# A change to a kernel

A Trainium2 kernel in raw Bass. Each change is traced through the code before it is run; then its result is given, and at the end why.

## The inputs

From the reference program:

~~~python
D_MODEL = 1024
BATCH = 1
SEQ = 512
DEPTH = 2
CHUNK = 64
HEAD_DIM = 64
NORM_EPS = 1e-6
D_FF = 2816
A_HEADS = 4
A_LEFT_CHUNKS = 8
A_REL_PAST = 128
A_REL_SIZE = CHUNK + A_REL_PAST
B_HEADS = 4
B_CONV = 4
C_Q_HEADS = 8
C_KV_HEADS = 2
C_WINDOW = 128
C_WINDOW_CHUNKS = C_WINDOW // CHUNK
ROPE_THETA = 10000.0
N_BRANCH = 3
N_ADA = 9
A_W = A_HEADS * HEAD_DIM
B_W = B_HEADS * HEAD_DIM
C_QW = C_Q_HEADS * HEAD_DIM
C_KVW = C_KV_HEADS * HEAD_DIM
IN_SIZES = (A_W, A_W, A_W, 3 * B_W, B_W, B_HEADS, B_HEADS, C_QW, C_KVW, C_KVW, N_BRANCH * D_MODEL)
IN_TOTAL = 3 * A_W + 4 * B_W + 2 * B_HEADS + C_QW + 2 * C_KVW + N_BRANCH * D_MODEL
F32 = jnp.float32
kernel_name = 'hybrid_chunk_causal_encoder_block'
_drawn_inputs = setup_inputs
def setup_inputs(seed: int = 0) -> dict:
    key = jax.random.key(seed)
    ks = jax.random.split(key, 24)
    def nrm(k, shape, scale):
        return jax.random.normal(k, shape, jnp.float32) * scale
    def gain(k, shape):
        return 1.0 + 0.05 * jax.random.normal(k, shape, jnp.float32)
    dt = jnp.exp(jax.random.uniform(ks[12], (DEPTH, B_HEADS), jnp.float32, math.log(1e-3), math.log(1e-1)))
    return {
        'x': nrm(ks[0], (BATCH, SEQ, D_MODEL), 1.0),
        'c': nrm(ks[1], (BATCH, D_MODEL), 1.0),
        'ada_w': nrm(ks[2], (DEPTH, D_MODEL, N_ADA * D_MODEL), 0.5 * D_MODEL ** -0.5),
        'ada_b': nrm(ks[3], (DEPTH, N_ADA * D_MODEL), 0.1),
        'ffn1_norm_g': gain(ks[4], (DEPTH, D_MODEL)),
        'ffn1_w_in': nrm(ks[5], (DEPTH, D_MODEL, 2 * D_FF), D_MODEL ** -0.5),
        'ffn1_w_out': nrm(ks[6], (DEPTH, D_FF, D_MODEL), D_FF ** -0.5),
        'mix_norm_g': gain(ks[7], (DEPTH, D_MODEL)),
        'mix_w_in': nrm(ks[8], (DEPTH, D_MODEL, IN_TOTAL), D_MODEL ** -0.5),
        'a_rel_bias': nrm(ks[9], (DEPTH, A_HEADS, A_REL_SIZE), 0.5),
        'b_conv_w': nrm(ks[10], (DEPTH, B_CONV, 3 * B_W), B_CONV ** -0.5),
        'b_a_log': jnp.log(jax.random.uniform(ks[11], (DEPTH, B_HEADS), jnp.float32, 1.0, 16.0)),
        'b_dt_bias': dt + jnp.log(-jnp.expm1(-dt)),
        'b_norm_g': gain(ks[13], (DEPTH, HEAD_DIM)),
        'c_sinks': nrm(ks[14], (DEPTH, C_Q_HEADS), 1.0),
        'w_up_a': nrm(ks[15], (DEPTH, A_W, D_MODEL), A_W ** -0.5),
        'w_up_b': nrm(ks[16], (DEPTH, B_W, D_MODEL), B_W ** -0.5),
        'w_up_c': nrm(ks[17], (DEPTH, C_QW, D_MODEL), C_QW ** -0.5),
        'mix_w_out': nrm(ks[18], (DEPTH, D_MODEL, D_MODEL), D_MODEL ** -0.5),
        'ffn2_norm_g': gain(ks[19], (DEPTH, D_MODEL)),
        'ffn2_w_in': nrm(ks[20], (DEPTH, D_MODEL, 2 * D_FF), D_MODEL ** -0.5),
        'ffn2_w_out': nrm(ks[21], (DEPTH, D_FF, D_MODEL), D_FF ** -0.5),
        'final_norm_g': gain(ks[22], (D_MODEL,)),
    }
def setup_inputs(seed=0):
    import zlib
    import numpy as np
    out = dict(_drawn_inputs(seed))
    spreads = {}
    factors = {'ffn1_norm_g': 5.019,
     'mix_norm_g': 3.318,
     'a_rel_bias': 3.478,
     'b_norm_g': 6.765,
     'c_sinks': 46.651,
     'ffn2_norm_g': 5.062}
    for name, (base, spread) in spreads.items():
        noise = np.random.default_rng([zlib.crc32(name.encode()), seed]).standard_normal(out[name].shape)
        drawn = base * np.exp(spread * noise) if base else spread * noise
        out[name] = jnp.asarray(drawn.astype(out[name].dtype))
    for name, factor in factors.items():
        out[name] = (out[name] * factor).astype(out[name].dtype)
    return out
~~~

## The kernel

This version passes the check below. Parts that the changes do not touch are left out, as marked.

~~~python
from contextlib import ExitStack
import numpy as np
import concourse.bass as bass
from concourse import mybir
F32 = mybir.dt.float32
F32R = mybir.dt.float32r
ALU = mybir.AluOpType
ACT = mybir.ActivationFunctionType
AX = mybir.AxisListType
P = 128
D_MODEL, SEQ, DEPTH = 1024, 512, 2
CHUNK, HEAD = 64, 64
# ... lines 13 to 15 left out
TT = SEQ // P
NCH = SEQ // CHUNK
# ... lines 18 to 29 left out
NEG = -1e30
assert 2 * (sum(F_HALF) * P) == 2 * D_FF and U_OUT + 8 == 2 * SUB
HEAD_OF_SLOT = (0, 2, 1, 3)
HALVES_IN_TURN = (0, 2, 1, 3)
# ... lines 34 to 46 left out
    def __init__(self, sem, per_layer, credit=0):
        self.sem, self.per_layer, self.credit = sem, per_layer, credit
    def at(self, layer, n):
        return layer * self.per_layer + (n + self.credit)
def encoder_kernel(nc, a, out):
    ctx = ExitStack()
    with ctx:
        base = [16512]
        def place(name, shape, dt, at=None):
            size = 4 * int(np.prod(shape[1:]))
            size = (size + 31) // 32 * 32
            off = base[0] if at is None else at
            if at is None:
                base[0] += size
            return nc.alloc_sbuf_tensor_at(name, shape, dt, offset=off)
        A0 = base[0]
        base[0] += 65536
        x = place("x", [P, KD, SEQ], F32)
        uh = place("uh", [P, KD, SEQ], F32R)
        ul = place("ul", [P, KD, SEQ], F32R)
# ... lines 67 to 83 left out
        ident = place("ident", [P, P], F32)
# ... lines 85 to 88 left out
        tri = place("tri", [P, P], F32)
        same_chunk = place("same_chunk", [P, P], F32)
        tri_c = place("tri_c", [P, CHUNK], F32)
        later_c = place("later_c", [P, CHUNK], F32)
        ident_c = place("ident_c", [P, CHUNK], F32)
# ... lines 94 to 101 left out
        conv_w = place("conv_w", [P, 6, 4], F32)
        small = place("small", [P, 32], F32)
# ... lines 104 to 113 stand in the diff
        sq = place("sq", [P, 2, SEQ], F32)
        first_t = [gate_hold[:, :], ssq[:, :], sq[:, 0, :], sq[:, 1, :]]
        h32 = place("h32", [P, 2, SEQ], F32, A0 + 57344)
        silu_s = place("silu_s", [P, 2, SEQ], F32, A0 + 61440)
# ... lines 118 to 124 left out
        bp = place("bp", [P, 8, SEQ], F32, W0)
        intra = place("intra", [P, TT, 4, CHUNK], F32, W0 + 16384)
# ... lines 127 to 130 left out
        st = place("st", [P, NCH + 1, 2, HEAD], F32, A0 + 12288)
        v_beta = place("v_beta", [P, 2, 4, HEAD], F32, A0 + 17408)
        Tm = place("Tm", [P, 8, CHUNK], F32, A0 + 26624)
        Um = place("Um", [P, 8, CHUNK], F32, A0 + 28672)
# ... lines 135 to 141 stand in the diff
        g_in = [[place(f"g_in{q}{b}", [P, SEQ], F32, tails[3 * q + b]) for b in range(3)] for q in range(2)]
        xn = [place(f"xn{d}", [P, SEQ], F32, tails[d]) for d in range(KD)]
        lT = [place("lT0", [P, 8, CHUNK], F32, A0 + 24576), place("lT1", [P, 8, CHUNK], F32, tails[6])]
        dcy = place("dcy", [P, 8, CHUNK], F32, tails[7])
# ... lines 146 to 148 left out
        sco = place("sco", [P, 8, 2 * P], F32, W0 + 16384)
        pT = place("pT", [P, TT, SEQ], F32, W0 + 24576)
# ... lines 151 to 156 stand in the diff
        arrived = [sig(f"arrived{j}", 16 * UNITS // RAW) for j in range(RAW)]
        hi_ready = sig("hi_ready", UNITS, RAW)
# ... lines 159 to 172 left out
        layer_in = sig("layer_in", 16 * 5)
# ... lines 174 to 201 left out
        in_done = sig("in_done", 44, 4)
        ab_mm = sig("ab_mm", 1)
        ab_copied = sig("ab_copied", 1)
# ... lines 205 to 213 left out
        l2_inv = sig("l2_inv", 4)
        qk_done = sig("qk_done", 4)
# ... lines 216 to 230 stand in the diff
        ct_done = sig("ct_done", 12)
        u_done = sig("u_done", 12)
# ... lines 233 to 361 left out
        def _(e):
            e.wait_ge(arrived[3].sem, 16)
            for t, src in ((tri, "tri"), (same_chunk, "same_chunk"), (tri_c, "tri_c"), (later_c, "later_c"), (ident_c, "ident_c"),
                           (cos, "cos"),
                           (sin, "sin"), (c_mask, "c_mask"), (a_mask, "a_mask")):
                e.dma_start(t[:, :], a[src]).then_inc(tables_in.sem, 16)
# ... lines 368 to 371 left out
            def load_rotated(l, i):
                e.wait_ge(in_done.sem, in_done.at(l, M_C + i + 1))
                if i < 2:
                    e.wait_ge(l2_mm.sem, l2_mm.at(l, i + 3))
                else:
                    e.wait_ge(rope_done.sem, rope_done.at(l, i - 1))
# ... lines 378 to 389 stand in the diff
                    for j in range(2):
                        load_unit(l, i, j, l * -ADA_LAYER + 2 * i + (ADA_LAYER - ADA_MAIN + j))
        @block.tensor
        def _(e):
# ... lines 394 to 524 left out
            def mixing(l):
                def proj(m):
                    e.wait_ge(in_done.sem, l * 44 + (m + 1))
                    unit(l, l * UNITS + (MIX + m), m, KD, m % 4, uh, ul)
                at_quarter = [0]
                def gates(quarters):
                    for _ in range(quarters):
# ... lines 532 to 534 left out
                        if part == 0:
# ... lines 536 to 539 left out
                            else:
                                e.wait_ge(in_done.sem, in_done.at(l, m if g >= 17 else m - 1))
                        unit(l, l * UNITS + (MIX + m), m, KD, gate_bank(g), uh, ul,
                             ks=range(2 * part, 2 * part + 2))
                def proj_a(i, ks=range(KD)):
                    if ks[0] == 0:
                        e.wait_ge(in_done.sem, in_done.at(l, M_A + i))
                    unit(l, l * UNITS + (MIX + M_A + i), M_A + i, KD, 7, uh, ul, ks=ks)
                e.wait_ge(in_done.sem, l * 44 + 2)
                first_units(l, l * UNITS + MIX, (0, 1), 1)
                e.wait_ge(in_done.sem, in_done.at(l, -1))
# ... lines 551 to 621 stand in the diff
                                for par, c in QUARTERS_IN_TURN:
                                    r = halves[par]
                                    c0 = (2 * q + tp) * P + c * CHUNK
                                    o0 = (4 * x2 + 2 * tp + pair) * CHUNK
                                    mm = e.matmul(PS[halves[c], 2 + par, o0:o0 + CHUNK], bp[r, 2 + pair, c0:c0 + CHUNK],
                                                  bp[r, (2 if x2 == 0 else 0) + pair, c0:c0 + CHUNK],
# ... lines 628 to 637 stand in the diff
                def squares(bank, lhs, rhs):
                    for ts in range(8):
                        for h in range(2):
                            r, o = halves[h], halves[h if rhs is None else 1 - h]
# ... lines 642 to 654 left out
                def updates(lv):
                    for ts in range(8):
                        for h in range(2):
                            mm = half_square(6, Ym[lv], Um, lv, 1, ts, h, False)
                        if lv < LEVELS - 1:
# ... lines 660 to 668 stand in the diff
                    if q:
                        gates(2)
                    for lv in range(LEVELS):
                        g = LEVELS * q + lv
                        e.wait_ge(ct_done.sem, ct_done.at(l, g + 1))
                        if lv == 0:
# ... lines 675 to 692 stand in the diff
                        if lv > 0:
# ... lines 694 to 700 left out
                    e.wait_ge(tok_done.sem, tok_done.at(l, 2 * (q + 1)))
# ... lines 702 to 704 left out
                    for tp in range(2):
                        for pair in range(2):
                            for c, par in QUARTERS_IN_TURN:
                                r, ts = halves[1 - c], 4 * tp + 2 * par + pair
# ... lines 709 to 715 left out
                for n in range(NCH):
# ... lines 717 to 720 left out
                    for s in HALVES_IN_TURN:
                        par, pair = s // 2, s % 2
# ... lines 723 to 729 left out
                    for s in HALVES_IN_TURN:
                        par, pair = s // 2, s % 2
# ... lines 732 to 736 left out
                for t in range(TT):
                    for pair in range(2):
                        o0 = (TT * pair + t) * CHUNK
                        for c, par in QUARTERS_IN_TURN:
                            ts = 2 * par + pair
                            mm = e.matmul(PS[halves[par], 6 + c, o0:o0 + CHUNK], u_val[halves[c], t, ts, :],
                                          intra[halves[c], t, ts, :], start=t == 0 and pair == 0, stop=True,
                                     skip_group_check=True)
                mm.then_inc(intra_mm.sem, 1)
                e.wait_ge(intra_mm.sem, intra_mm.at(l, 1))
                for n in range(NCH):
                    for s in HALVES_IN_TURN:
                        par, pair = s // 2, s % 2
                        r = halves[par]
                        o0 = (TT * pair + n // 2) * CHUNK
                        mm = e.matmul(PS[r, 6 + n % 2, o0:o0 + CHUNK], st[r, n, pair, :],
                                      bp[r, pair, n * CHUNK:(n + 1) * CHUNK], start=False, stop=True,
                                      skip_group_check=True)
# ... lines 755 to 930 left out
        def _(e):
# ... lines 932 to 965 left out
            def ffn(l, s, first, last):
                base_f = 22 * (s // 2)
                for half, F in enumerate(F_HALF):
                    f0 = base_f + F_HALF[0] * half
                    def use_in(i, j):
# ... lines 971 to 980 left out
                        else:
                            e.wait_ge(h_done.sem, f + 3)
                            dst = hh[:, bass.ds(2 * i + j // 2, 1), :].rearrange("p a n -> p (a n)")
# ... lines 984 to 1001 left out
            def mixing(l):
# ... lines 1003 to 1020 left out
                def gate_step(g):
# ... lines 1022 to 1028 left out
                    e.activation(hold[:, :], PS[:, gate_bank(g), :], ACT.Copy).then_inc(in_done.sem, 1)
                    if g >= 17:
                        ahead(MIX + m)
                    e.wait_ge(in_done.sem, in_done.at(l, m + 1))
                    e.dma_start(gates_dram[g], hold[:, :]).then_inc(gate_out[g % 2].sem, 16)
                def ab_nonlinear():
                    e.wait_ge(ab_v.sem, ab_v.at(l, 2))
                    e.activation(sc[:, 80:96], sc[:, 64:80], ACT.Abs).then_inc(ab_a.sem, 1)
                    e.wait_ge(ab_a.sem, ab_a.at(l, 1))
                    e.activation(sc[:, 96:112], sc[:, 80:96], ACT.Exp, scale=-1.0).then_inc(ab_a.sem, 1)
                    e.activation(sc[:, 224:228], small[:, 4:8], ACT.Exp).then_inc(ab_a.sem, 1)
                    e.wait_ge(ab_a.sem, ab_a.at(l, 2))
                    e.activation(sc[:, 112:128], sc[:, 96:112], ACT.Ln, bias=eps[:, 1:2]).then_inc(ab_a.sem, 1)
# ... lines 1042 to 1050 stand in the diff
                        e.activation(bp[:, m - 2, :], t_buf[:, m % 2, :], ACT.Silu).then_inc(conv_silu.sem, 1)
                    if 8 <= m <= 11:
# ... lines 1053 to 1056 left out
                        e.activation(sq[:, i % 2, :], bp[:, i, :], ACT.Square).then_inc(l2_sq.sem, 1)
                    if 9 <= m <= 12:
                        i = m - 9
                        if i >= 2:
                            e.wait_ge(qk_done.sem, qk_done.at(l, i - 1))
# ... lines 1062 to 1080 stand in the diff
                        if lv >= 1:
                            e.wait_ge(y_mm.sem, y_mm.at(l, g + 1))
                            e.activation(half_columns(Ym[lv], lv, 0), half_bank(5, lv), ACT.Copy)\
# ... lines 1084 to 1090 left out
                    for c in range(2):
                        by_chunk = wT[:, :, 2 * P * q:2 * P * (q + 1)].rearrange("p a (t c n) -> p c t a n", t=2, c=2)
                        last = e.activation(by_chunk[:, c, :, :, :], PS[:, 6 + c, 0:4 * CHUNK]
                                            .rearrange("p (t a n) -> p t a n", t=2, a=2), ACT.Copy)
                    last.then_inc(uw_done.sem, 1)
# ... lines 1096 to 1098 left out
                for c in range(2):
                    by_chunk = bp[:, 4:6, :].rearrange("p a n -> p (a n)").rearrange("p (u c n) -> p c u n", c=2, n=CHUNK)
                    last = e.activation(by_chunk[:, c, :, :], PS[:, 6 + c, :].rearrange("p (u n) -> p u n", n=CHUNK), ACT.Copy)
                last.then_inc(o_done.sem, 1)
# ... lines 1103 to 1163 left out
                for t in range(TT):
                    w = (t + 1) * P
                    e.wait_ge(negmax_done.sem, negmax_done.at(l, 4 + t + 1))
                    for h in range(4):
                        sh = sco[:, 2 * h:2 * h + 2, :].rearrange("p a n -> p (a n)")
                        last = e.activation(sh[:, 0:w], sh[:, 0:w], ACT.Exp, bias=mx[:, 16 + h:17 + h],
# ... lines 1170 to 1182 left out
                def sigmoids(d):
                    e.wait_ge(gate_back[d % 2].sem, gate_back[d % 2].at(l, 48 * (d // 2 + 1)))
                    for b in range(3):
                        last = e.activation(g_in[d % 2][b][:, :], g_in[d % 2][b][:, :], ACT.Sigmoid)
# ... lines 1187 to 1245 left out
        def _(e):
# ... lines 1247 to 1378 left out
            def mixing(l):
                def ahead(n):
                    split(l, (n + 2) // 4, 0, (n + 2) % 4, KD)
                def ab_decay():
                    e.wait_ge(ab_a.sem, ab_a.at(l, 4))
                    STT(out=sc[:, 192:208], in0=sc[:, 64:80], scalar=0.0, in1=sc[:, 112:128], op0=ALU.max, op1=ALU.add)\
                        .then_inc(ab_v.sem, 1)
                    e.wait_ge(ab_v.sem, ab_v.at(l, 3))
                    STT(out=by_t(0), in0=by_t(192), scalar=-1.0,
                        in1=sc[:, 224:228].unsqueeze(1).broadcast_to([P, TT, 4]), op0=ALU.mult, op1=ALU.mult)\
                        .then_inc(ab_v.sem, 1)
# ... lines 1390 to 1397 stand in the diff
                        e.reciprocal(h32[:, i % 2, :], h32[:, i % 2, :]).then_inc(l2_inv.sem, 1)
# ... lines 1399 to 1410 stand in the diff
                        ahead(MIX + m)
                    if m < 6:
                        e.wait_ge(in_done.sem, in_done.at(l, m + 1))
# ... lines 1414 to 1422 left out
                    if m == 6:
                        TTo(a_bias[:, :, :], a_bias[:, :, :], a_mask[:, :].unsqueeze(1).broadcast_to([P, 4, 2 * P]),
                            ALU.add).then_inc(bias_masked.sem, 1)
# ... lines 1426 to 1435 stand in the diff
                        TTo(by_t(64), sc[:, 32:64].rearrange("p (t s) -> p t s", t=TT)[:, :, 0:4],
                            small[:, 0:4].unsqueeze(1).broadcast_to([P, TT, 4]), ALU.add).then_inc(ab_v.sem, 1)
# ... lines 1438 to 1444 stand in the diff
                tiles = lambda v: v[:, :, :].rearrange("p (t s) n -> p t s n", t=2)
# ... lines 1446 to 1476 stand in the diff
                    tp = t % 2
                    for r, o in ACROSS:
                        TTo(slots(v_beta[o, tp, :, :]), heads(PS[r, 4, 256:512]), per_head(16 + 4 * t, r), ALU.mult)
                        TTo(slots(k_beta[o, tp, :, :]), heads(PS[r, 4, 0:256]), per_head(192 + 4 * t, r), ALU.mult)
                    TTo(slots(k_dec[:, t, :, :]), heads(PS[:, 4, 0:256]), per_head(160 + 4 * t), ALU.mult)\
                        .then_inc(tok_done.sem, 1)
                def rope(i):
                    e.wait_ge(rot_in[i % 2].sem, rot_in[i % 2].at(l, 64 * (i // 2 + 1)))
                    TTo(sq[:, i % 2, :], sq[:, i % 2, :], sin[:, :], ALU.mult).then_inc(rot_step.sem, 1)
# ... lines 1486 to 1495 stand in the diff
                        g = LEVELS * q + lv
# ... lines 1497 to 1500 left out
                        TTo(cT[:, :, :], lT[q][:, :, :], by_s(level_mask[:, lv, :]), ALU.mult).then_inc(ct_done.sem, 1)
# ... lines 1502 to 1505 left out
                    for r, o in ACROSS:
# ... lines 1507 to 1512 stand in the diff
                            e.wait_ge(y_mm.sem, y_mm.at(l, g + 1))
                            TTo(Tm[:, :, :], by_s(ident_c[:, :]), ps8(7), ALU.subtract).then_inc(tm_done.sem, 1)
# ... lines 1515 to 1520 left out
                        if lv >= 1:
                            e.wait_ge(z_mm.sem, z_mm.at(l, 5 * q + lv))
                            if lv < LEVELS - 1:
                                first = half_columns(Tm, lv, 0)
                                TTo(first, first, half_bank(7, lv), ALU.subtract).then_inc(tm_done.sem, 1)
                            e.wait_ge(u_done.sem, u_done.at(l, g))
                            second = half_columns(Um, lv, 1)
                            TTo(second, second, half_bank(6, lv), ALU.subtract).then_inc(u_done.sem, 1)
# ... lines 1529 to 1532 left out
                        if q + 1 < PAIRS:
# ... lines 1534 to 1539 stand in the diff
                e.memset(st[:, 0, :, :], 0.0).then_inc(st_zero.sem, 1)
                e.wait_ge(uw_done.sem, uw_done.at(l, PAIRS))
                e.wait_ge(qe_done.sem, qe_done.at(l, PAIRS))
                e.wait_ge(st_zero.sem, st_zero.at(l, 1))
                for n in range(NCH):
                    t, pb = n // 2, 64 * (n % 2)
                    e.wait_ge(ws_mm.sem, ws_mm.at(l, n + 1))
                    for par in range(2):
                        v = u_val[pb:pb + 64, t, 2 * par:2 * par + 2, :]
                        last = TTo(v, v, PS[pb:pb + 64, 2 + par, 0:2 * HEAD].rearrange("p (a n) -> p a n", a=2),
                                   ALU.subtract)
                    last.then_inc(vnew_done.sem, 1)
                    e.wait_ge(kv_mm.sem, kv_mm.at(l, n + 1))
# ... lines 1553 to 1559 stand in the diff
                        ahead(MIX + gate_unit(11 + n // 2))
                ahead(MIX + gate_unit(15))
                ahead(MIX + gate_unit(16))
                def normalised(i):
# ... lines 1564 to 1569 left out
                    e.wait_ge(in_done.sem, in_done.at(l, 7 + i))
                    TTo(bp[:, 4 + i, :], bp[:, 4 + i, :], bp[:, 6 + i, :], ALU.mult).then_inc(on_step.sem, 1)
                def normalised_lo(i):
                    e.wait_ge(ob_hi.sem, ob_hi.at(l, i + 1))
                    TTo(ol[:, 2 + i, :], bp[:, 4 + i, :], oh[:, 2 + i, :], ALU.subtract).then_inc(ob_lo.sem, 1)
                def score_maxima_c(t):
                    e.wait_ge(s_mm.sem, s_mm.at(l, t + 1))
                    scores = PS[:, 2 * (t % 2):2 * (t % 2) + 2, :].rearrange("p b (c n) -> p (b c) n", c=4)
                    if t == 0:
                        STT(out=sco[:, :, 0:P], in0=scores, scalar=HEAD ** -0.5,
                            in1=c_mask[:, :].unsqueeze(1).broadcast_to([P, 8, P]),
                            op0=ALU.mult, op1=ALU.add).then_inc(bias_done.sem, 1)
# ... lines 1582 to 1659 left out
                for d in range(KD):
# ... lines 1661 to 1664 left out
                    for b in (2, 1):
                        e.wait_ge(up_part.sem, up_part.at(l, 2 * d + 3 - b))
                        last = TTo(up_m[:, b, :], g_in[d % 2][b][:, :], PS[:, 3 * (d % 2) + b, :], ALU.mult)
# ... lines 1668 to 1753 left out
def _layout(i):
# ... lines 1755 to 1802 left out
    o["ones_mean"] = np.full((P, P), 1.0 / D_MODEL, f32)
    o["eps"] = np.stack([np.full(P, EPS, f32), np.ones(P, f32), np.zeros(P, f32)], 1)
    o["tri"] = (same & (q <= c)).astype(f32)
# ... lines 1806 to 1812 stand in the diff
    o["cos"] = np.tile(np.cos(ang).astype(f32), (4, 1))
    o["sin"] = np.concatenate([np.sin(-ang), np.sin(ang)] * 2).astype(f32)
# ... lines 1815 to 1832 left out
~~~

## The check

Each version is built for the chip and then run in the instruction-level simulator with its race detector on. The run must end, and the outputs must be finite and agree with the reference within bounds. A version can fail by a data race, a semaphore race, a deadlock, NaN or inf, wrong values, a read of memory that it has not written, or a refusal by the build. The simulator fills memory that was never written with NaN and refuses most reads of bytes that still belong to an earlier tile. The race detector takes semaphore waits and drains, with what follows from them, as order. Queue order serves between TensorE's matmuls and transposes, except in the row-tile case below; on another engine it does not order a compute instruction's write after an earlier compute instruction's read, whatever the distance. It also counts as data races, when nothing orders them, two engines on one PSUM bank and 32-partition quadrant, reads included; two matmuls from different row tiles of one tiling mode into one bank and quadrant; and two Pool instructions in which different Q7 cores both read or both write the same 16 partitions, the cores being counted from each operand's start partition. A wait on an engine's compute instruction covers its earlier compute instructions. Most reads of SBUF or PSUM bytes last written under another tensor's name are refused, padding included.

## Change 1, to the kernel above

~~~diff
--- before.py
+++ after.py
@@ -104,10 +104,11 @@
         ab_w = place("ab_w", [P, KD, 32], F32)
         sc = place("sc", [P, 256], F32)
         mx = place("mx", [P, 64], F32)
-        egl = place("egl", [P, TT, 2, 2], F32)
+        egl = place("egl", [P, 2, NCH], F32)
         root_tok = place("root_tok", [P, TT], F32)
         rstd_tok = place("rstd_tok", [P, TT], F32)
         ab_T = place("ab_T", [P, SEQ], F32)
+        gb = place("gb", [P, 2 * 8 * CHUNK], F32)
         warm = place("warm", [P, 2], F32)
         gate_hold = place("gate_hold", [P, SEQ], F32)
         ssq = place("ssq", [P, SEQ], F32)
@@ -135,7 +136,8 @@
         Ym = [None] + [place(f"Ym{v}", [P, 8, CHUNK], F32, at)
                        for v, at in enumerate((A0 + 30720, A0 + 4096, A0 + 6144, W0 + 28672, W0 + 30720), 1)]
         cT = place("cT", [P, 8, CHUNK], F32, A0 + 20480)
-        eg = place("eg", [P, 2, 2, P], F32, A0 + 22528)
+        eg = place("eg", [P, 2, SEQ], F32, A0 + 12288)
+        bb = place("bb", [P, 2 * 8 * CHUNK], F32, A0)
         pc = place("pc", [P, 6, SEQ], F32, W0)
         tails = [RAW0 + j * KMAX * 512 + 4096 for j in range(4)] + [WH0 + j * KMAX * 512 + 4096 for j in range(4)]
         ct = [place(f"ct{j}", [P, SEQ], F32, tails[j]) for j in range(6)]
@@ -151,6 +153,9 @@
         up_m = place("up_m", [P, 5, SEQ], F32, W0 + 12288)
         assert base[0] <= 229368, base[0]
         PS = ctx.enter_context(nc.psum_tensor("PS", [P, 8, SEQ], F32))
+        g_rows = nc.dram_tensor("g_rows", (2, TT, 4, CHUNK), F32, kind="Internal").ap()
+        b_rows = nc.dram_tensor("b_rows", (2, TT, 4, CHUNK), F32, kind="Internal").ap()
+        h_rows = nc.dram_tensor("h_rows", (4, SEQ), F32, kind="Internal").ap()
         gates_dram = nc.dram_tensor("gates_dram", (24, P, SEQ), F32, kind="Internal").ap()
         def sig(name, per_layer=0, credit=0):
             return Signal(ctx.enter_context(nc.semaphore(name)), per_layer, credit)
@@ -216,15 +221,20 @@
         ab_v = sig("ab_v", 7)
         ab_a = sig("ab_a", 7)
         gc_mm = sig("gc_mm", 1)
-        gcb_mm = sig("gcb_mm", 2)
-        eg_mm = sig("eg_mm", 2)
-        bb_mm = sig("bb_mm", 2)
+        rows_mm = sig("rows_mm", 1)
+        rows_done = sig("rows_done", 2)
+        rows_out = sig("rows_out", 16 * 5)
+        gb_in = sig("gb_in", 16 * 2)
+        bb_in = sig("bb_in", 16 * 2)
+        eg_in = sig("eg_in", 16 * 2)
+        diff_step = sig("diff_step", 2)
+        db_done = sig("db_done", 2)
         kk_mm = sig("kk_mm", 2)
         tr_mm = sig("tr_mm", 4)
         diff_done = sig("diff_done", 2)
         decay_done = sig("decay_done", 2)
-        eg_done = sig("eg_done", 2)
-        mask_step = sig("mask_step", 4)
+        eg_done = sig("eg_done", 1)
+        mask_step = sig("mask_step", 2)
         lt_done = sig("lt_done", 2)
         tok_done = sig("tok_done", 4)
         qe_done = sig("qe_done", 2)
@@ -378,12 +388,31 @@
                 for p0 in range(0, P, 32):
                     p1 = p0 + 32 if p0 % 64 == 0 else p0 - 32
                     e.dma_start(sq[p0:p0 + 32, i % 2, :], ct[i][p1:p1 + 32, :]).then_inc(rot_in[i % 2].sem, 16)
+            def spread_rows(l):
+                e.wait_ge(rows_done.sem, rows_done.at(l, 2))
+                for c in range(2):
+                    for dst, r in ((g_rows, slice(0, 4)), (b_rows, slice(32, 36))):
+                        e.dma_start(dst[c].rearrange("t s j -> s t j"),
+                                    ab_T[r, :].rearrange("s (t k j) -> s t k j", k=2, j=CHUNK)[:, :, c, :])\
+                            .then_inc(rows_out.sem, 16)
+                e.dma_start(h_rows, ab_T[0:4, :]).then_inc(rows_out.sem, 16)
+                e.wait_ge(rows_out.sem, rows_out.at(l, 80))
+                for c in range(2):
+                    half = slice(64 * c, 64 * c + 64)
+                    for dst, src, there in ((gb[half, :], g_rows[c:c + 1].rearrange("c t s j -> c (t s j)"), gb_in),
+                                            (bb[half, :], b_rows[c:c + 1].rearrange("c t s j -> c (t s j)"), bb_in)):
+                        e.dma_start(dst, src.broadcast_to([64, 16 * CHUNK])).then_inc(there.sem, 16)
+                for par in range(2):
+                    e.dma_start(eg[64 * par:64 * par + 64, :, :].rearrange("p a n -> p (a n)"),
+                                h_rows[2 * par:2 * par + 2, :].rearrange("(o a) n -> o (a n)", o=1).broadcast_to([64, 2 * SEQ]))\
+                        .then_inc(eg_in.sem, 16)
             for l in range(DEPTH):
                 with e.Fori(0, ADA_MAIN // 2) as i:
                     for j in range(2):
                         load_unit(l, i, j, l * ADA_LAYER + 2 * i + (ADA_FIRST + j))
                 for j in range(2):
                     load_unit(l, ADA_MAIN // 2, j, l * -ADA_LAYER + (ADA_LAYER + j))
+                spread_rows(l)
                 for i in range(5):
                     load_rotated(l, i)
                 with e.Fori(ADA_MAIN // 2 + 1, ADA_LAYER // 2) as i:
@@ -551,71 +580,48 @@
                 third_unit(l, l * UNITS + MIX, 1, 2)
                 for m in range(3, 9):
                     proj(m)
-                e.wait_ge(layer_in.sem, layer_in.at(l, 80))
-                for i, v in enumerate((uh, ul, uh, ul)):
-                    for g in range(4):
-                        k = g + 4 * (i // 2)
-                        mm = e.matmul(PS[32 * g:32 * g + 32, 6, :], ab_w[:, k, :], v[:, k, :].bitcast(F32),
-                                      start=i == 0, stop=i == 3, skip_group_check=True)
-                mm.then_inc(ab_mm.sem, 1)
-                for i in range(4):
-                    proj(9 + i)
-                    if i == 0:
+                    if m == 5:
+                        e.wait_ge(layer_in.sem, layer_in.at(l, 80))
+                        for i, v in enumerate((uh, ul, uh, ul)):
+                            for g in range(4):
+                                k = g + 4 * (i // 2)
+                                mm = e.matmul(PS[32 * g:32 * g + 32, 6, :], ab_w[:, k, :], v[:, k, :].bitcast(F32),
+                                              start=i == 0, stop=i == 3, skip_group_check=True)
+                        mm.then_inc(ab_mm.sem, 1)
+                    if m == 7:
                         e.wait_ge(tables_in.sem, 16 * 10)
                         e.wait_ge(ab_copied.sem, ab_copied.at(l, 1))
                         for t in range(TT):
                             mm = e.matmul(PS[:, 6, 8 * t:8 * t + 8], ab_T[:, t * P:(t + 1) * P], ident_q[:, 0:8],
                                           start=True, stop=True)
                         mm.then_inc(ab_tr.sem, 1)
+                for i in range(4):
+                    proj(9 + i)
+                    if i == 1:
+                        e.wait_ge(ab_v.sem, ab_v.at(l, 4))
+                        e.wait_ge(ab_a.sem, ab_a.at(l, 5))
+                        for t in range(TT):
+                            for r, c, table in ((slice(0, 4), 0, tri), (slice(32, 36), 16, ident)):
+                                mm = e.matmul(PS[r, 7, t * P:(t + 1) * P], sc[:, c + 4 * t:c + 4 * t + 4], table[:, :],
+                                              start=True, stop=True, skip_group_check=True)
+                        mm.then_inc(rows_mm.sem, 1)
+                        e.matmul(PS[:, 6, 32:48], tri[:, :], sc[:, 0:16], start=True, stop=True)
+                        e.matmul(PS[:, 6, 48:64], same_chunk[:, :], sc[:, 0:16], start=True, stop=True)\
+                            .then_inc(gc_mm.sem, 1)
                     e.wait_ge(l2_sq.sem, l2_sq.at(l, i + 1))
                     if i >= 2:
                         e.wait_ge(l2_root.sem, l2_root.at(l, i - 1))
                     e.matmul(PS[:, 4 + i % 2, :], same_chunk[:, :], sq[:, i % 2, :], start=True, stop=True)\
                         .then_inc(l2_mm.sem, 1)
                 proj(13)
-                e.wait_ge(ab_v.sem, ab_v.at(l, 4))
-                e.matmul(PS[:, 6, 32:48], tri[:, :], sc[:, 0:16], start=True, stop=True)
-                e.matmul(PS[:, 6, 48:64], same_chunk[:, :], sc[:, 0:16], start=True, stop=True).then_inc(gc_mm.sem, 1)
                 gates(2)
                 e.wait_ge(qk_done.sem, qk_done.at(l, 4))
                 e.wait_ge(conv_silu.sem, conv_silu.at(l, 6))
-                e.wait_ge(in_done.sem, in_done.at(l, 14))
-                e.wait_ge(ab_a.sem, ab_a.at(l, 5))
-                e.wait_ge(ab_v.sem, ab_v.at(l, 5))
+                e.wait_ge(in_done.sem, in_done.at(l, 12))
                 halves = (slice(0, 64), slice(64, 128))
-                def run_decay(q):
+                def key_products(q):
                     if q:
-                        e.wait_ge(tok_done.sem, tok_done.at(l, 2 * q))
-                    for r in halves:
-                        e.matmul(PS[r, 4 if q else 5, :], later_c[r, :],
-                                 ident_c[r, :].unsqueeze(1).broadcast_to([64, 8, CHUNK]), start=True, stop=False,
-                                 skip_group_check=True)
-                    for ts in range(8):
-                        t, s = 2 * q + ts // 4, ts % 4
-                        for r in halves:
-                            mm = e.matmul(PS[r, 4 if q else 5, ts * CHUNK:(ts + 1) * CHUNK],
-                                          sc[r, 4 * t + s:4 * t + s + 1].broadcast_to([64, CHUNK]), tri_c[r, :],
-                                          start=False, stop=True, skip_group_check=True)
-                    mm.then_inc(gcb_mm.sem, 1)
-                def decay_by_column(q):
-                    if q:
-                        e.wait_ge(diff_done.sem, diff_done.at(l, q + 1))
-                    for tp in range(2):
-                        for s in HALVES_IN_TURN:
-                            par, pair = s // 2, s % 2
-                            g = 4 * (2 * q + tp) + s
-                            mm = e.matmul(PS[halves[par], 4 if q else 7, (2 * tp + pair) * P:(2 * tp + pair + 1) * P],
-                                          sc[:, g:g + 1].broadcast_to([P, 64]), tri[:, :], start=True, stop=True)
-                    mm.then_inc(eg_mm.sem, 1)
-                def beta_and_products(q):
-                    if q:
-                        e.wait_ge(eg_done.sem, eg_done.at(l, q + 1))
-                    for ts in range(8):
-                        g = 16 + 4 * (2 * q + ts // 4) + ts % 4
-                        for r in halves:
-                            mm = e.matmul(PS[r, 4 if q else 6, ts * CHUNK:(ts + 1) * CHUNK],
-                                          sc[r, g:g + 1].broadcast_to([64, CHUNK]), ident_c[r, :], start=True, stop=True)
-                    mm.then_inc(bb_mm.sem, 1)
+                        e.wait_ge(qe_done.sem, qe_done.at(l, q))
                     for x2 in range(2):
                         for tp in range(2):
                             for pair in range(2):
@@ -628,10 +634,8 @@
                                                   start=True, stop=True)
                     mm.then_inc(kk_mm.sem, 1)
                 def by_token(t):
-                    if t % 2:
+                    if t:
                         e.wait_ge(tok_done.sem, tok_done.at(l, t))
-                    elif t:
-                        e.wait_ge(lt_done.sem, lt_done.at(l, t // 2 + 1))
                     for y in range(4):
                         mm = e.transpose(PS[:, 4, y * P:(y + 1) * P], bp[:, 2 + y, t * P:(t + 1) * P], ident[:, :])
                     mm.then_inc(tr_mm.sem, 1)
@@ -660,9 +664,7 @@
                             for h in range(2):
                                 mm = half_square(7, Um, Ym[lv], lv, 0, ts, h, True)
                     return mm
-                run_decay(0)
-                beta_and_products(0)
-                decay_by_column(0)
+                key_products(0)
                 by_token(0)
                 gates(4)
                 for q in range(PAIRS):
@@ -675,18 +677,14 @@
                             if q:
                                 e.wait_ge(uw_done.sem, uw_done.at(l, q))
                             else:
-                                e.wait_ge(eg_done.sem, eg_done.at(l, 1))
+                                e.wait_ge(rows_done.sem, rows_done.at(l, 2))
                             squares(7, cT, None).then_inc(y_mm.sem, 1)
                         else:
                             e.wait_ge(tm_done.sem, tm_done.at(l, 5 * q + lv))
                             left_products(lv).then_inc(y_mm.sem, 1)
                         if q + 1 < PAIRS:
-                            if lv == 2:
-                                run_decay(q + 1)
-                            if lv == 3:
-                                decay_by_column(q + 1)
                             if lv == 4:
-                                beta_and_products(q + 1)
+                                key_products(q + 1)
                         if lv == 0 and q:
                             by_token(2 * q)
                         gates(GATES_Y[g])
@@ -1042,9 +1040,20 @@
                     e.activation(sc[:, 16:32].rearrange("p (t s) -> p t s", t=TT),
                                  sc[:, 32:64].rearrange("p (t s) -> p t s", t=TT)[:, :, 4:8], ACT.Sigmoid)\
                         .then_inc(ab_a.sem, 1)
+                def decays(q):
+                    e.wait_ge(diff_done.sem, diff_done.at(l, q + 1))
+                    if q:
+                        e.wait_ge(lt_done.sem, lt_done.at(l, q))
+                        e.wait_ge(qe_done.sem, qe_done.at(l, q))
+                    e.activation(dcy[:, :, :], lT[q][:, :, :], ACT.Exp).then_inc(decay_done.sem, 1)
                 for m in range(14):
                     if m == 13:
-                        ab_nonlinear()
+                        e.wait_ge(ab_v.sem, ab_v.at(l, 6))
+                        e.activation(sc[:, 176:192], sc[:, 128:144], ACT.Exp).then_inc(ab_a.sem, 1)
+                        e.activation(sc[:, 160:176], sc[:, 208:224], ACT.Exp).then_inc(ab_a.sem, 1)
+                        decays(0)
+                        e.wait_ge(eg_in.sem, eg_in.at(l, 32))
+                        e.activation(eg[:, :, :], eg[:, :, :], ACT.Exp).then_inc(eg_done.sem, 1)
                     project(m, bp[:, m, :] if m < M_C else ct[m - M_C][:, :], m % 4)
                     if 2 <= m <= 7:
                         e.wait_ge(conv_done.sem, conv_done.at(l, m - 1))
@@ -1062,19 +1071,15 @@
                         e.wait_ge(l2_mm.sem, l2_mm.at(l, i + 1))
                         e.activation(h32[:, i % 2, :], PS[:, 4 + i % 2, :], ACT.Sqrt, bias=eps[:, 0:1])\
                             .then_inc(l2_root.sem, 1)
-                e.wait_ge(ab_v.sem, ab_v.at(l, 6))
-                e.activation(sc[:, 176:192], sc[:, 128:144], ACT.Exp).then_inc(ab_a.sem, 1)
-                e.activation(sc[:, 160:176], sc[:, 208:224], ACT.Exp).then_inc(ab_a.sem, 1)
-                def decays(q):
-                    e.wait_ge(diff_done.sem, diff_done.at(l, q + 1))
-                    if q:
-                        e.wait_ge(lt_done.sem, lt_done.at(l, q))
-                        e.wait_ge(qe_done.sem, qe_done.at(l, q))
-                    e.activation(dcy[:, :, :], lT[q][:, :, :], ACT.Exp).then_inc(decay_done.sem, 1)
-                    e.wait_ge(eg_mm.sem, eg_mm.at(l, q + 1))
-                    e.activation(eg[:, :, :, :].rearrange("p t a n -> p (t a n)"), PS[:, 4 if q else 7, :], ACT.Exp)\
-                        .then_inc(eg_done.sem, 1)
-                decays(0)
+                    if m == 6:
+                        e.wait_ge(ab_mm.sem, ab_mm.at(l, 1))
+                        e.activation(ab_T[:, :], PS[:, 6, :], ACT.Copy).then_inc(ab_copied.sem, 1)
+                    if m == 8:
+                        ab_nonlinear()
+                    if m == 10:
+                        e.wait_ge(rows_mm.sem, rows_mm.at(l, 1))
+                        for r in (slice(0, 4), slice(32, 36)):
+                            e.activation(ab_T[r, :], PS[r, 7, :], ACT.Copy).then_inc(rows_done.sem, 1)
                 for q in range(PAIRS):
                     for lv in range(LEVELS):
                         g = LEVELS * q + lv
@@ -1390,8 +1395,30 @@
                 e.wait_ge(layer_in.sem, layer_in.at(l, 80))
                 e.wait_ge(tables_in.sem, 16 * 10)
                 by_t = lambda c: sc[:, c:c + 16].rearrange("p (t s) -> p t s", t=TT)
+                by_s = lambda m: m.unsqueeze(1).broadcast_to([P, 8, CHUNK])
+                pair_of = lambda m, q: m[:, 512 * q:512 * q + 512].rearrange("p (s n) -> p s n", s=8)
+                def differences(q):
+                    e.wait_ge(gb_in.sem, gb_in.at(l, 32))
+                    TTo(lT[q][:, :, :], pair_of(gb, q), sc[:, 128 + 8 * q:136 + 8 * q].unsqueeze(2)
+                        .broadcast_to([P, 8, CHUNK]), ALU.subtract).then_inc(diff_step.sem, 1)
+                    e.wait_ge(diff_step.sem, diff_step.at(l, q + 1))
+                    TTo(lT[q][:, :, :], lT[q][:, :, :], by_s(later_c[:, :]), ALU.add).then_inc(diff_done.sem, 1)
+                def betas(q):
+                    e.wait_ge(decay_done.sem, decay_done.at(l, q + 1))
+                    e.wait_ge(bb_in.sem, bb_in.at(l, 32))
+                    TTo(lT[q][:, :, :], dcy[:, :, :], pair_of(bb, q), ALU.mult).then_inc(db_done.sem, 1)
                 times_root(l, MIX, (0, 1), (bp[:, 0, :], bp[:, 1, :]))
                 for m in range(14):
+                    if m == 9:
+                        ab_decay()
+                    if m == 11:
+                        e.wait_ge(gc_mm.sem, gc_mm.at(l, 1))
+                        e.tensor_copy(sc[:, 128:160], PS[:, 6, 32:64]).then_inc(ab_v.sem, 1)
+                        e.wait_ge(ab_v.sem, ab_v.at(l, 5))
+                        TTo(sc[:, 208:224], sc[:, 144:160], sc[:, 128:144], ALU.subtract).then_inc(ab_v.sem, 1)
+                    if m == 13:
+                        e.wait_ge(ab_v.sem, ab_v.at(l, 6))
+                        differences(0)
                     if m >= 10:
                         i = m - 10
                         e.wait_ge(l2_root.sem, l2_root.at(l, i + 1))
@@ -1399,12 +1426,6 @@
                         e.wait_ge(l2_inv.sem, l2_inv.at(l, i + 1))
                         STT(out=bp[:, i, :], in0=bp[:, i, :], scalar=HEAD ** -0.5 if i < 2 else 1.0,
                             in1=h32[:, i % 2, :], op0=ALU.mult, op1=ALU.mult).then_inc(qk_done.sem, 1)
-                    if m == 13:
-                        ab_decay()
-                        e.wait_ge(gc_mm.sem, gc_mm.at(l, 1))
-                        e.tensor_copy(sc[:, 128:160], PS[:, 6, 32:64]).then_inc(ab_v.sem, 1)
-                        e.wait_ge(ab_v.sem, ab_v.at(l, 5))
-                        TTo(sc[:, 208:224], sc[:, 144:160], sc[:, 128:144], ALU.subtract).then_inc(ab_v.sem, 1)
                     if m < 6:
                         ahead(MIX + m + 2)
                     elif m >= 8:
@@ -1426,10 +1447,7 @@
                     if m == 7:
                         for lv in range(1, LEVELS):
                             e.memset(Ym[lv][:, :, :], 0.0)
-                    if m == 8:
-                        e.wait_ge(ab_mm.sem, ab_mm.at(l, 1))
-                        e.tensor_copy(ab_T[:, :], PS[:, 6, :]).then_inc(ab_copied.sem, 1)
-                    if m == 9:
+                    if m == 7:
                         e.wait_ge(ab_tr.sem, ab_tr.at(l, 1))
                         e.tensor_copy(sc[:, 32:64], PS[:, 6, 0:32]).then_inc(ab_v.sem, 1)
                         e.wait_ge(ab_v.sem, ab_v.at(l, 1))
@@ -1438,7 +1456,6 @@
                 gate_mods(l, 1)
                 e.wait_ge(ab_a.sem, ab_a.at(l, 7))
                 TTo(sc[:, 192:208], sc[:, 16:32], sc[:, 176:192], ALU.mult).then_inc(ab_v.sem, 1)
-                by_s = lambda m: m.unsqueeze(1).broadcast_to([P, 8, CHUNK])
                 heads = lambda v: v.rearrange("p (a b n) -> p b a n", a=2, b=2)
                 slots = lambda v: v.rearrange("p (b a) n -> p b a n", a=2)
                 ps8 = lambda b: PS[:, b, :].rearrange("p (s n) -> p s n", s=8)
@@ -1446,31 +1463,26 @@
                 def per_head(c, r=slice(0, P)):
                     return sc[r, c:c + 4].rearrange("p (b a) -> p b a", a=2).unsqueeze(3)\
                         .broadcast_to([r.stop - r.start, 2, 2, HEAD])
-                def differences(q):
-                    e.wait_ge(gcb_mm.sem, gcb_mm.at(l, q + 1))
-                    TTo(lT[q][:, :, :], ps8(4 if q else 5), sc[:, 128 + 8 * q:136 + 8 * q].unsqueeze(2)
-                        .broadcast_to([P, 8, CHUNK]), ALU.subtract).then_inc(diff_done.sem, 1)
-                def products(q, x2, dst):
+                def products(q, x2, dst, factor):
                     for par in range(2):
                         last = TTo(dst[:, :, 2 * par:2 * par + 2, :],
                                    PS[:, 2 + par, 256 * x2:256 * x2 + 256].rearrange("p (t a n) -> p t a n", t=2, a=2),
-                                   tiles(dcy)[:, :, 2 * par:2 * par + 2, :], ALU.mult)
-                    last.then_inc(mask_step.sem, 1)
+                                   factor[:, :, 2 * par:2 * par + 2, :], ALU.mult)
+                    return last
                 def within(q):
-                    e.wait_ge(decay_done.sem, decay_done.at(l, q + 1))
                     e.wait_ge(kk_mm.sem, kk_mm.at(l, q + 1))
-                    products(q, 1, intra[:, 2 * q:2 * q + 2, :, :])
+                    products(q, 1, intra[:, 2 * q:2 * q + 2, :, :], tiles(dcy)).then_inc(mask_step.sem, 1)
                 def lower(q):
-                    products(q, 0, tiles(lT[q]))
-                    e.wait_ge(bb_mm.sem, bb_mm.at(l, q + 1))
-                    e.wait_ge(mask_step.sem, mask_step.at(l, 2 * q + 2))
-                    TTo(lT[q][:, :, :], lT[q][:, :, :], ps8(4 if q else 6), ALU.mult).then_inc(lt_done.sem, 1)
+                    e.wait_ge(kk_mm.sem, kk_mm.at(l, q + 1))
+                    e.wait_ge(db_done.sem, db_done.at(l, q + 1))
+                    products(q, 0, tiles(lT[q]), tiles(lT[q])).then_inc(lt_done.sem, 1)
                 def decayed_q(q):
                     e.wait_ge(kk_mm.sem, kk_mm.at(l, q + 1))
-                    e.wait_ge(eg_done.sem, eg_done.at(l, q + 1))
-                    e.tensor_copy(egl[:, 2 * q:2 * q + 2, :, :], eg[:, :, :, CHUNK - 1::CHUNK])
-                    v = bp[:, 0:2, 2 * P * q:2 * P * (q + 1)].rearrange("p a (t n) -> p t a n", t=2)
-                    TTo(v, v, eg[:, :, :, :], ALU.mult).then_inc(qe_done.sem, 1)
+                    if q == 0:
+                        e.wait_ge(eg_done.sem, eg_done.at(l, 1))
+                        e.tensor_copy(egl[:, :, :], eg[:, :, CHUNK - 1::CHUNK])
+                    v = bp[:, 0:2, 2 * P * q:2 * P * (q + 1)]
+                    TTo(v, v, eg[:, :, 2 * P * q:2 * P * (q + 1)], ALU.mult).then_inc(qe_done.sem, 1)
                 def tokens(t):
                     e.wait_ge(tr_mm.sem, tr_mm.at(l, t + 1))
                     e.wait_ge(ab_v.sem, ab_v.at(l, 7))
@@ -1486,10 +1498,8 @@
                     TTo(ct[i][:, :], ct[i][:, :], cos[:, :], ALU.mult).then_inc(rot_step.sem, 1)
                     e.wait_ge(rot_step.sem, rot_step.at(l, 2 * i + 2))
                     TTo(ct[i][:, :], ct[i][:, :], sq[:, i % 2, :], ALU.add).then_inc(rope_done.sem, 1)
-                differences(0)
-                within(0)
+                betas(0)
                 lower(0)
-                decayed_q(0)
                 for q in range(PAIRS):
                     e.wait_ge(lt_done.sem, lt_done.at(l, q + 1))
                     def blocks(lv):
@@ -1507,6 +1517,9 @@
                         last = TTo(Um[o, :, :], ident_c[r, :].unsqueeze(1).broadcast_to([64, 8, CHUNK]), cT[r, :, :],
                                    ALU.subtract)
                     last.then_inc(u_done.sem, 1)
+                    if q == 0:
+                        within(0)
+                        decayed_q(0)
                     for lv in range(LEVELS):
                         g = LEVELS * q + lv
                         if lv == 0:
@@ -1534,6 +1547,7 @@
                             if lv == 2:
                                 differences(q + 1)
                             if lv == 4:
+                                betas(q + 1)
                                 within(q + 1)
                             if lv == 5:
                                 decayed_q(q + 1)
@@ -1553,7 +1567,7 @@
                     if n >= 1:
                         e.wait_ge(st_done.sem, st_done.at(l, n))
                     for pair in range(2):
-                        last = STT(out=st[:, n + 1, pair, :], in0=st[:, n, pair, :], scalar=egl[:, t, pair, n % 2:n % 2 + 1],
+                        last = STT(out=st[:, n + 1, pair, :], in0=st[:, n, pair, :], scalar=egl[:, pair, n:n + 1],
                                    in1=PS[:, 4 + n % 2, pair * HEAD:(pair + 1) * HEAD], op0=ALU.mult, op1=ALU.add)
                     last.then_inc(st_done.sem, 1)
                     if n % 2 == 0:
@@ -1806,7 +1820,7 @@
     o["same_chunk"] = same.astype(f32)
     q, c = r(P)[:, None] % CHUNK, r(CHUNK)[None, :]
     o["tri_c"], o["ident_c"] = (q <= c).astype(f32), (q == c).astype(f32)
-    o["later_c"] = np.where(q < c, NEG, 0.0).astype(f32)
+    o["later_c"] = np.where(c < q, NEG, 0.0).astype(f32)
     o["level_mask"] = np.stack([(c // 2 ** v == q // 2 ** v + 1) & (q // 2 ** v % 2 == 0) for v in range(LEVELS)], 1).astype(f32)
     inv = np.float32(10000.0) ** (-np.arange(32, dtype=f32) / np.float32(32))
     ang = np.arange(SEQ, dtype=f32)[None, :] * inv[:, None].astype(f32)
~~~

### Trace

1. Hunks in order, content only.
 - Placement: `egl` becomes [P,2,8], still 64 B. `gb` adds 4096 B. `eg` moves to A0+12288 (4096 B) and `bb` is placed at A0 (4096 B).
 - DRAM: `g_rows`, `b_rows`, `h_rows`.
 - Semaphores: `gcb_mm`, `eg_mm`, `bb_mm` go. `rows_*`, `gb_in`, `bb_in`, `eg_in`, `diff_step`, `db_done` come. `eg_done` is 1 and `mask_step` 2 per layer.
 - DMA queue: `spread_rows` runs before `load_rotated`.
 - TensorE: the ab matmuls move to m=5 and the transposes to m=7. Row matmuls go to bank 7 and gc to bank 6 after `proj(10)`. `key_products` replaces three functions.
 - ScalarE: copies to `ab_T` at m=6 and m=10, `ab_nonlinear` at m=8, exps at m=13.
 - VectorE: `differences`, `betas`, `lower`, `within`, `decayed_q` are rewritten.
 - Table: `later_c` is flipped.

2. Space. Only `gb` grows `base[0]`, by 4096 B. Lines 67 to 83 and others that place buffers are left out, so the total against `base[0] <= 229368` cannot be formed.

3. Overlaps of the moved tensors. `bb` ends at A0+4096, where `Ym[2]` begins. `eg` spans A0+12288 to 16384, inside `st` (4608 B from the same start). Does `e.memset(st[:, 0, :, :], 0.0)` race with reads of `eg`? Its 512 B are `eg[:, 0, 0:128]`, read by the `egl` copy and by `decayed_q(0)`. Vector queue order does not order that write after those reads. At lv=2 of q=0, however, `e.wait_ge(u_done.sem, u_done.at(l, g))` needs the lv=1 Vector increment, issued after `decayed_q(0)`, so the reads are covered. `decayed_q(1)` reads columns 256:512; `st[:, n+1]` first reaches those after `qe_done.at(l, PAIRS)`. Lines 127 to 130 may place others near A0; they are unseen.

4. Do the DMAs into `bb` and `eg` overwrite A0 bytes still in use? They follow `rows_done` 2, hence `rows_mm`, hence every earlier TensorE read of the feed-forward data in A0. Layer 1's copy follows the same chain, long after layer 0's `st` uses.

5. Early matmuls. The m=5 block waits `layer_in` 80, then writes four 32-partition groups of bank 6, all with K=128. ScalarE at m=6 waits `ab_mm` and copies all of bank 6 to `ab_T`. TensorE at m=7 waits `ab_copied` before rewriting bank 6. VectorE at m=7 waits `ab_tr` and makes `ab_v` 1 and 2. ScalarE at m=8 waits `ab_v` 2 and reaches `ab_a` 5. VectorE at m=9 waits `ab_a` 4 and reaches `ab_v` 4. TensorE after `proj(10)` waits `ab_v` 4 and `ab_a` 5.

6. Is there a cycle there? Vector splits unit m+4 while m<6 and unit m+2 from m=8, so units 9 and 10 are split before `proj(9)` and `proj(10)` need Vector beyond m=8. ScalarE at m=10 waits `l2_mm` 2 and then `rows_mm`; TensorE issues both on its i=1 pass, needing `l2_sq` 2 from ScalarE m=9. Vector at m=11 waits `gc_mm` from that pass. Every wait points back.

7. Row contents. `PS[0:4, 7, ...]` receives the sum over k of `sc[k, 4t+s]*tri[k, n]`, the cumulative g inside a chunk; partitions 32 to 35 receive beta through `ident`. Each column is written once with `start=True`, so clearing bits loses no sum. Both use K=128, so no second row tile. Destinations start at 0 and 32, legal column tiles.

8. ScalarE overwrites `ab_T` rows 0:4 and 32:36 after `rows_mm`, which covers the transposes' reads. DMA reads follow `rows_done` 2. Bank 7 is next written by `squares(7, ...)`, behind `rows_done` 2. The bank 6 gc read by Vector precedes `ct_done`, on which `updates` depends.

9. DMA shapes. `dst[c]` as (4,TT,64) matches `ab_T` viewed as s t k j with k=c. Five stores give `rows_out` 80, and the queue waits for 80 before reading DRAM. That is the completion wait the Trainium skill (DMA: Bandwidth & Descriptors) requires between dependent DMAs. Each of `gb_in`, `bb_in`, `eg_in` counts two DMAs and is waited at the full 32, so no partial count can satisfy a wait.

10. Indices. Column t*256+s*64+j of `gb`, cut at 512*q, gives t=2q and 2q+1 with eight slots, matching `sc[:, 128+8q:136+8q]`. Half c holds chunk c. `eg` half par, pair a, is row 2*par+a, the old slot numbering. `egl[:, pair, n:n+1]` is column 64n+63, equal to old `egl[:, t, pair, n%2]`.

11. Was flipping `later_c` right? The removed matmul used it as stationary operand, giving `later_c[n, p]`: NEG where n<p. The new add uses `later_c[p, n]` with NEG where c<q, the same mask. The exponent becomes about -1e30, so the exp is 0, not infinity.

12. Can ScalarE at m=13 hang? It waits `ab_v` 6 (Vector m=11), `diff_done` 1 (start of Vector m=13) and `eg_in` 32. Vector m=13 waits `gb_in` before needing `l2_root` 4, which ScalarE m=12 gave. The DMA queue must first finish the ADA loads written above `spread_rows`. Their slot waits are inside `load_unit`, left out; no printed line ties them to Vector beyond m=13.

13. Removed TensorE waits. `in_done` falls from 14 to 12: `kk` writes banks 2 and 3, last used by proj(10) and proj(11), read by count 12. Dropping `ab_v` 5 leaves bank 6 behind `ct_done`. `by_token(2)` now waits `tok_done` 2, and bank 4 no longer carries decay tiles.

14. In-place work. The two steps of `differences` are separated by `diff_step`. `betas` waits `decay_done`, which also ends ScalarE's read of `lT`. `lower` waits `db_done` and `kk_mm`; the element-for-element overwrite uses one PSUM and one SBUF input. `decays(1)` waits `qe_done` 1, after `within(0)` and `betas(0)` read `dcy`. `key_products(1)` waits the same count, covering reads of banks 2 and 3 by `lower(0)` and `within(0)`.

15. Layer 1 reuse. Storing new rows waits for the new `rows_done`, behind layer 0's consumption. Vector waited `gb_in` and `bb_in`, ScalarE `eg_in`, so earlier DRAM reads are finished.

16. No failure follows from the printed lines. The riskiest new access is the `st` memset over `eg`, closed by the `u_done` wait at lv=2. Left over are the unseen space total, the unseen A0 neighbours of `bb`, and the ADA slot waits before `spread_rows`. The expectation is a pass.

Verdict before the run: it passes the check (chance of passing: 74 in 100).

### Result

The version passed the check. It also gave the right result on a Trainium2 chip.

## Why change 1 passed

A near version failed with a data race:

~~~text
RaceCondition: Single-core race (core 0)
READ(sc_88) without proper synchronization with prior op WRITE(sc_88) which is Activation instruction #192, but this READ is only synchronized with Activation instructions through #191.
Prior Instruction I-10954 : ACT Activation out=[dt.float32@sc_88_set+16:[[256, 128], [1, 16]]] in=[dt.float32@sc_88_set+36:[[256, 128], [8, 4], [1, 4]], 0, 1, 0] func=ActivationFunctionType.Sigmoid  update:S[ab_a]++1
[cut]
~~~

From that version to this one:

~~~diff
--- before.py
+++ after.py
@@ -600,4 +600,5 @@
                     if i == 1:
                         e.wait_ge(ab_v.sem, ab_v.at(l, 4))
+                        e.wait_ge(ab_a.sem, ab_a.at(l, 5))
                         for t in range(TT):
                             for r, c, table in ((slice(0, 4), 0, tri), (slice(32, 36), 16, ident)):
~~~

The row matmuls are the weak place. They read cumulative-g inputs from `sc[:, 0:16]` and beta from `sc[:, 16:32]`, moved up to just after `proj(10)`. Per the code, `ab_nonlinear` raises `ab_a` five times: Abs, Exp, Exp, Ln, then the Sigmoid that writes beta. `ab_decay` waits only for `ab_a` 4, then brings `ab_v` to 4. So `e.wait_ge(ab_v.sem, ab_v.at(l, 4))` covers ScalarE through Ln, not the Sigmoid; `e.wait_ge(ab_a.sem, ab_a.at(l, 5))` closes it.

The near version lacks only that line. Its message names the write: a Sigmoid to `sc_88` at +16, Activation #192, `update:S[ab_a]++1`, while the read is synchronized only through #191, likely the Ln. The reader is not named; it is likely the `(slice(32, 36), 16, ident)` matmul. The rule, from the checker and the skill pages alike, is that engines are unordered without a semaphore; a wait on an earlier ScalarE instruction does not cover a later one. Before the change, beta was also guarded by `ab_a` 5, ahead of `run_decay(0)`. What the near version does on a chip is not run.

The trace in hindsight. The forecast was right. Step 5 decided it: it counted `ab_a` to 5, saw VectorE wait for only 4, and listed both TensorE waits. It did not say that `ab_v` 4 leaves the Sigmoid uncovered, so the deciding risk was recorded but not argued; step 16 ranked the `st` memset first instead. Step 8's "Bank 7 is next written by `squares(7, ...)`" rested on `gate_bank`, which is left out. Steps 2, 3 and 12 rested on left-out space, neighbours of A0 and slot waits; step 4 rested on unseen A0 use too. The passing run settles these doubts for this version: it built, ended and raised no race in the simulator, and it also gave the right result on the chip.

To carry over. When matmuls are moved earlier to read a scratch tile filled by several instructions of another engine, check for each column range read that some wait reaches its own writer's count or that of a later compute instruction of that engine. A wait obtained through a third engine covers, of the writer's work, only what that engine's own waits before its increment cover.
